# A change to a kernel

A Trainium2 kernel in raw Bass. Each change is traced through the code before it is run; then its result is given, and at the end why.

## The inputs

From the reference program:

~~~python
D_MODEL = 1024
BATCH = 1
SEQ = 256
DEPTH = 1
D_MIX = D_MODEL
N_MIXERS = 4
GROUP_W = D_MIX // N_MIXERS
CONF_KERNEL = 31
CONF_GROUPS = 4
GN_EPS = 1e-5
SCONV_KERNEL = 3
ATT_HEADS = 4
HEAD_DIM = GROUP_W // ATT_HEADS
MOBA_BLOCK = 256
MOBA_TOP_K = 3
Q_BLOCK = 128
LRU_BLOCKS = 4
LRU_BLOCK_W = GROUP_W // LRU_BLOCKS
LRU_CONV = 4
LRU_C = 8.0
D_FF = 4 * D_MODEL
RMS_EPS = 1e-6
CONF_COLS = 2 * GROUP_W
SC_COLS = 3 * GROUP_W
ATT_COLS = 3 * GROUP_W
LRU_COLS = 2 * GROUP_W
IN_COLS = CONF_COLS + SC_COLS + ATT_COLS + LRU_COLS
DEPTH_2 = 2
N_META = 16
N_A_LAYERS = DEPTH_2 // 2
N_B_LAYERS = DEPTH_2 - N_A_LAYERS
POOL_WINDOWS = (2, 4, 8, 16)
POOL_GROUP = D_MODEL // len(POOL_WINDOWS)
SB_HEADS = 16
SB_HEAD_DIM = D_MODEL // SB_HEADS
PEER_HEADS = 8
PEER_N_KEYS = 128
PEER_N_EXPERTS = PEER_N_KEYS * PEER_N_KEYS
PEER_TOPK = 16
PEER_QUERY_DIM = 256
PEER_HALF = PEER_QUERY_DIM // 2
PEER_CHUNK = 16
EPS = 1e-6
_drawn_inputs = setup_inputs
def setup_inputs(seed=0):
    out = dict(first_inputs(seed))
    for name, value in second_inputs(seed + 1).items():
        if name != "x":
            out[name + "_2"] = value
    return out
def setup_inputs(seed=0):
    import zlib
    import numpy as np
    out = dict(_drawn_inputs(seed))
    spreads = {}
    factors = {'conf_dw_b': 2.699,
     'conf_gn_b': 4.446,
     'lru_ba': 8.0,
     'lru_bx': 8.0,
     'norm_mix_2': 6.02,
     'norm_ffn_2': 3.685,
     'kv_norm_2': 6.039,
     'k_norm_2': 8.0,
     'q_norm_2': 8.0}
    for name, (base, spread) in spreads.items():
        noise = np.random.default_rng([zlib.crc32(name.encode()), seed]).standard_normal(out[name].shape)
        drawn = base * np.exp(spread * noise) if base else spread * noise
        out[name] = __import__('jax').numpy.asarray(drawn.astype(out[name].dtype))
    for name, factor in factors.items():
        out[name] = (out[name] * factor).astype(out[name].dtype)
    return out
~~~

## The kernel

This version passes the check below. Parts that the changes do not touch are left out, as marked.

~~~python
import math
from contextlib import ExitStack
import concourse.bass as bass
from concourse import mybir
F32, BF16 = mybir.dt.float32, mybir.dt.bfloat16
I32, U32 = mybir.dt.int32, mybir.dt.uint32
ALU = mybir.AluOpType
ACT = mybir.ActivationFunctionType
X = mybir.AxisListType.X
P = 128
BANK = 512
D = 1024
KD = D // P
T = 256
NT = T // P
META = 16
L = META + T
GW = 256
NC = GW // P
DFF = 4096
CHUNK = 512
FT = CHUNK // P
CONF_K, SC_K, LRU_K = 31, 3, 4
ATT_H, HD = 4, 64
LRU_C = 8.0
EPS, GN_EPS = 1e-6, 1e-5
PH, KEYS, TOPK = 8, 128, 16
EXPERTS = KEYS * KEYS
RING = 8
RING_W = 6
DEEP = 4
NEG = -1.0e30
MASKED = -3.0e38
POOL_GROUPS = 4
V_CONF = 0
V_SC = V_CONF + CONF_K * NC
V_LRUW = V_SC + SC_K * NC
V_DWB = V_LRUW + LRU_K * NC
V_GNG, V_GNB, V_LRUB, V_BA, V_BX, V_LAM = (V_DWB + NC * i for i in range(1, 7))
V_CHAN = V_LAM + NC
G_PREMIX, G_PREMLP, G_MIX0, G_KV, G_MIX1 = (V_CHAN + KD * i for i in range(5))
V_GAIN = 5 * KD
V_K = V_CHAN + V_GAIN
V_Q = V_K + 1
VECS = V_Q + 1
def program(nc, x, pre_mix_g, w_in, conf_dw_w, conf_dw_b, conf_gn_g, conf_gn_b, sconv_w, lru_conv_w,
# ... lines 47 to 50 left out
    with ctx:
        def sb(name, shape, dt=F32):
            return ctx.enter_context(nc.sbuf_tensor(name, shape, dt))
        named, count = {}, {}
        def S(name):
            if name not in named:
                named[name] = nc.alloc_semaphore(name=name)
                count[name] = 0
            return named[name]
# ... lines 60 to 69 left out
        W = 16912
        big = sb("big", [P, W + 16384])
        h = sb("residual", [P, 3, D])
        hn = sb("normed", [P, NT, D])
        ua = sb("ua", [P, 18 * 256])
        sc = sb("sc", [P, 17 * 256])
        gb = sb("gain_rows", [P, 2, D])
        vec = sb("vectors", [P, VECS])
# ... lines 78 to 110 left out
        ps = ctx.enter_context(nc.psum_tensor("ps", [P, 8 * BANK], F32))
        def bank(b, n=1):
            return ps[:, BANK * b:BANK * (b + n)]
        def cut(ap, lo, a, b):
            return ap[:, lo:lo + a * b].rearrange("p (a b) -> p a b", a=a)
        win = [cut(big, 4096 * c, KD, CHUNK) for c in range(5)]
        wout = cut(big, 5 * 4096, KD, D)
        tail = 28672
        alibi = cut(big, tail, ATT_H, 384)
        soft = cut(big, tail + 1536, ATT_H, 384)
        bd = big[:, tail + 3072:tail + 3584].rearrange("p (w c n) -> p w c n", w=2, c=NC)
        alibi_i = big[:, tail + 3584:tail + 3968].bitcast(I32)
        probs_t = cut(big, 0, ATT_H, 384)
        r_s, i_s, a_s, th_s, b_s = (cut(big, 1536 + 512 * i, NC, T) for i in range(5))
        sg, ub, uc, uq, uk, uv, gg, xc, gd = (cut(ua, 512 * i, NC, T) for i in range(9))
        zpad = cut(sc, 0, NC, CONF_K - 1 + T)
        spad = cut(sc, 572, NC, SC_K - 1 + T)
        xpad = cut(sc, 1088, NC, LRU_K - 1 + T)
        conv = cut(sc, 1606, NC, T)
        ht = cut(sc, 2118, KD, T)
        yt = hn[:, :, :].rearrange("p t (a n) -> p (t a) n", n=T)
        tmp = sc[:, 0:2048].rearrange("p (t n) -> p t n", t=NT)
        lam = [lam_s[:, NC * i:NC * (i + 1)] for i in range(6)]
        vrows = gb[:, 1, 0:P]
        grows = gb[:, 1, P:2 * P]
        w1b = [cut(big, 4096, KD, CHUNK), cut(big, 8192, KD, CHUNK)]
        w2b = [cut(big, 12288, FT, D), cut(big, 0, FT, D)]
        h2t = cut(ua, 0, KD, T)
        relu = cut(sc, 0, 2, T)
        act2 = cut(sc, 512, 4, T)
        KV0 = META + P
        keys_t0 = gb[:, :, :].rearrange("p a (j n) -> p (a j) n", n=KEYS)
        hnt = cut(big, 6144, KD, L)
        pooled = cut(big, 13312, KD, L)
        poolw = cut(big, 4096, 2 * POOL_GROUPS, GW)
        scale_row, ffn0_row = big[:, 12288:13312], big[:, 0:1024]
        ffn0_rows = big[:, 9344:10368]
        q_rows = [ua[:, 1024 + 256 * i:1280 + 256 * i] for i in range(2)]
        q_cols = [ua[:, 1536 + 256 * i:1792 + 256 * i] for i in range(2)]
        band, before = cut(ua, 2048, POOL_GROUPS, P), cut(ua, 2560, POOL_GROUPS, META)
        meta_before, meta_band = (cut(ua[0:META], 2624 + 64 * i, POOL_GROUPS, META) for i in range(2))
        hnm = ua[0:META, 2752:2752 + D]
        meta_t, meta_pooled = (cut(ua, 3776 + P * i, KD, META) for i in range(2))
        spread = ua[0:META, 4032:4032 + P]
        meta_poolw = hn[:, :, :].rearrange("p t (a n) -> p (t a) n", n=GW)
        meta_keys = hn[:, :, :].rearrange("p t (j n) -> p (t j) n", n=KEYS)
        meta_scale, meta_gain = gb[0:META, 0, :], sc[0:META, 1536:1536 + D]
        meta_rows = sc[0:META, 2560:2560 + D]
        meta_bank, meta_banks = bank(6), bank(6, 2)
        UP_BANKS = 2
        meta_q = sc[:, 3584:3584 + BANK]
        HEAD = P + META
        q_meta = cut(big, W + 2048, 2, PH * HEAD)
        meta_x, meta_sum = big[:, W + 4608:W + 4608 + D], big[:, W + 5632:W + 5632 + D]
        meta_ring = [big[:, W + 8192 + D * i:W + 8192 + D * (i + 1)] for i in range(RING)]
        scores = cut(sc, 0, 2 * PH + 1, 256)
        wq_peer = cut(big, W, KD, 2 * D)
        unseen, seen = big[:, 16512:16512 + L], big[:, 16784:16784 + P]
        ring_w = [big[:, W + D * i:W + D * (i + 1)] for i in range(RING_W)]
        kv_in = [cut(big, W + 6144, KD, META + P), cut(big, W + 6144, KD, P)]
        att_y = cut(big, W + 6144, KD, P)
        raw, sq, rows_n = (big[:, W + 7296 + D * i:W + 7296 + D * (i + 1)] for i in range(3))
        raw_m, kn_m = (big[0:HD, W + 10368 + BANK * i:W + 10368 + BANK * (i + 1)] for i in range(2))
        rows_m = big[0:META, W + 10368:W + 11392]
        Z = (META + P, L)
        tanh = [cut(big, W + 10368, 4, z) for z in Z]
        keep = [cut(big, W + 11456, 4, z + 1) for z in Z]
        wt = cut(big, W + 12548, 2, 4 * P)
        q_in = cut(big, W + 12548, KD, P)
# ... lines 180 to 182 left out
        v_meta = gb[0:META, 1, :]
        keys_t1 = cut(sc, 0, 2 * PH, KEYS)
        ring_at = [8320, 10368, 12416, 14464, 2048, 4096, 0]
        early_slot, late_slot = hn[:, :, :].rearrange("p t d -> p (t d)"), big[:, W + 14336:W + 16384]
        X_TILES = [(P, t, META + P * t) for t in range(NT)]
        META_TILE = (META, NT, 0)
        def normed(t):
            return (ffn0_rows, hn[:, 1, :])[t]
        def tile_banks(t):
            return bank(2 * t, 2)
        def act_squares(act, rows, t, tag, scratch):
            step(act, nc.scalar.activation(scratch[0:rows], h[0:rows, t, :], ACT.Square,
                                           accum_out=stats[0:rows, t:t + 1]), "act_order")
            act_root_mean(act, rows, t, tag)
# ... lines 197 to 202 left out
        def ffn0_transposes(pe, t):
            pe.wait_ge(S("ffn0_normed"), t + 1)
            for k in range(KD):
                last = nc.tensor.transpose(bank(4 * t + k // 4)[:, P * (k % 4):P * (k % 4 + 1)],
                                           normed(t)[:, P * k:P * (k + 1)], ident[:])
            last.then_inc(S("ffn0_t"), 1)
        def ffn0_transposes_out(dve, t):
            at = first_column(t)
            dve.wait_ge(S("ffn0_t"), t + 1)
            for j in range(2):
                nc.vector.tensor_copy(hnt[:, 4 * j:4 * j + 4, at:at + P], cut(bank(4 * t + j), 0, 4, P))\
                    .then_inc(S("ffn0_t_out"), 1)
        QUADS = 4
        TOK = P // QUADS
        def tile_units(layer, t):
            return [(layer, t, g, half) for g in range(QUADS) for half in range(2)]
        UNITS = tile_units(0, 0) + tile_units(0, 1) + tile_units(1, 0) + tile_units(1, 1)
        L0_UNITS = 16
        META_UNIT = len(UNITS)
        SPLIT, SLOTS = TOPK * L0_UNITS, TOPK * len(UNITS)
        SLOT_MOVES = 7 * TOPK
        def first_column(t):
            return META + P * t
        def opens_group(u):
            return u == 0 or UNITS[u][:3] != UNITS[u - 1][:3]
        def closes_group(u):
            return u + 1 == len(UNITS) or opens_group(u + 1)
        def group_of(u):
            return sum(opens_group(i) for i in range(u + 1)) - 1
# ... lines 232 to 239 left out
        def loaded(n):
            return S(f"pair{n % RING}_loaded{n // SPLIT}")
        def loads_of(n):
            return 16 * (n % SPLIT // RING + 1)
        rows_x = bank(2, 2)
        def ffn0_norm(dve, t):
            dve_inverse_rms(dve, t, P, t, "ffn0")
            step(dve, nc.vector.scalar_tensor_tensor(normed(t), h[:, t, :], stats[:, 9 + t:10 + t], ffn0_row,
                                                     ALU.mult, ALU.mult), "ffn0_normed")
        def queries_pe(pe, u):
            _, t, g, half = UNITS[u]
            at = first_column(t) + TOK * g
            if u >= 2:
                pe.wait_ge(S("q_rows_out"), u - 1)
            for k in range(KD):
                for j in range(QUADS):
                    cols = D * half + 256 * j
                    last = nc.tensor.matmul(bank(4 + u % 2)[TOK * j:TOK * (j + 1), 0:256], hnt[:, k, at:at + TOK],
                                            wq_peer[:, k, cols:cols + 256], start=(k == 0), stop=(k == KD - 1))
            last.then_inc(S("q_rows_done"), 1)
        def queries_act(act, u):
            act.wait_ge(S("q_rows_done"), u + 1)
            if u >= 2:
                act.wait_ge(S("q_t"), u - 1)
            nc.scalar.activation(q_rows[u % 2], bank(4 + u % 2)[:, 0:256], ACT.Copy).then_inc(S("q_rows_out"), 1)
        def query_columns_pe(pe, u):
            pe.wait_ge(S("q_rows_out"), u + 1)
            if u >= 1:
                pe.wait_ge(S("q_out"), u)
            for p in range(2):
                last = nc.tensor.transpose(bank(6)[:, P * p:P * (p + 1)], q_rows[u % 2][:, P * p:P * (p + 1)], ident[:])
            last.then_inc(S("q_t"), 1)
        def query_columns_act(act, u):
            act.wait_ge(S("q_t"), u + 1)
            if u >= 2:
                act.wait_ge(S("ffn0_scores_done"), u - 1)
            nc.scalar.activation(q_cols[u % 2], bank(6)[:, 0:256], ACT.Copy).then_inc(S("q_out"), 1)
        def scores0_pe(pe, u):
            half = UNITS[u][3]
            pe.wait_ge(S("q_out"), u + 1)
            if u >= 1:
                pe.wait_ge(S("ffn0_scores_out"), u)
            for j in range(QUADS):
                for p in range(2):
                    last = nc.tensor.matmul(bank(7)[TOK * j:TOK * (j + 1), P * p:P * (p + 1)],
                                            q_cols[u % 2][:, P * p + TOK * j:P * p + TOK * (j + 1)],
                                            keys_t0[:, 2 * (QUADS * half + j) + p, :], start=True, stop=True)
            last.then_inc(S("ffn0_scores_done"), 1)
        def scores0_act(act, u):
            act.wait_ge(S("ffn0_scores_done"), u + 1)
            nc.scalar.activation(scores[:, u, :], bank(7)[:, 0:256], ACT.Copy).then_inc(S("ffn0_scores_out"), 1)
        FIRST = 4
        def peer_head_pe(pe):
            pe.wait_ge(S("ffn0_t_out"), 2)
            pe.wait_ge(S("peer_wq0_loaded"), 32)
            queries_pe(pe, 0)
            query_columns_pe(pe, 0)
            pe.wait_ge(S("keys0_loaded"), 16)
            scores0_pe(pe, 0)
            queries_pe(pe, 1)
            query_columns_pe(pe, 1)
            scores0_pe(pe, 1)
            pe.wait_ge(S("h1"), 2)
            unit_rows(pe, 0)
            queries_pe(pe, 2)
            queries_pe(pe, 3)
            for u in range(2, FIRST):
                query_columns_pe(pe, u)
                scores0_pe(pe, u)
            ffn0_transposes(pe, 1)
        def peer_head_act(act):
            act.wait_ge(S("h1"), 1)
            act_squares(act, P, 0, "ffn0", ua[:, 0:D])
            queries_act(act, 0)
            query_columns_act(act, 0)
            scores0_act(act, 0)
            act.wait_ge(S("h1"), 2)
            act_squares(act, P, 1, "ffn0", sc[:, 1024:2048])
            queries_act(act, 1)
            query_columns_act(act, 1)
            scores0_act(act, 1)
            queries_act(act, 2)
            queries_act(act, 3)
            for u in range(2, FIRST):
                query_columns_act(act, u)
                scores0_act(act, u)
        def late_queries_pe(pe, x):
            u = FIRST + x
            if x == 0:
                pe.wait_ge(S("ffn0_t_out"), 4)
            if FIRST <= u - 2 < L0_UNITS:
                scores0_pe(pe, u - 2)
            if FIRST <= u - 1 < L0_UNITS:
                query_columns_pe(pe, u - 1)
            if u < L0_UNITS:
                queries_pe(pe, u)
        def late_queries_act(act, x):
            u = FIRST + x
            if FIRST <= u - 2 < L0_UNITS:
                scores0_act(act, u - 2)
            if FIRST <= u - 1 < L0_UNITS:
                query_columns_act(act, u - 1)
            if u < L0_UNITS:
                queries_act(act, u)
        META_SCORES = 16
        def score_slot(u):
            return u if u < L0_UNITS else META_SCORES if u == META_UNIT else PH + u % PH
        def scores_ready(dve, u):
            if u == META_UNIT:
                return
            if u < L0_UNITS:
                dve.wait_ge(S("ffn0_scores_out"), u + 1)
            else:
                _, t, _, half = UNITS[u]
                dve.wait_ge(S("f_scores_out"), 2 * t + half + 1)
        def route(dve, u, stage):
            v = nc.vector
            meta = u == META_UNIT
            at, layer = (0, 0) if meta else (u % DEEP, UNITS[u][0])
            row = 2.0 if meta else 1.0
            w0, w1, w2 = (work[:, i, :] for i in range(3))
            square = [P, TOPK, TOPK]
            def done(instruction):
                dve.drain()
            def top16(values, index, source, rest):
                done(v.max(values[:, 0:8], source))
                done(v.max_index(index[:, 0:8], values[:, 0:8], source))
                done(v.match_replace(rest, values[:, 0:8], source, MASKED))
                done(v.max(values[:, 8:16], rest))
                done(v.max_index(index[:, 8:16], values[:, 8:16], rest))
            if stage < 2:
                if stage == 0:
                    scores_ready(dve, u)
                part = slice(P * stage, P * (stage + 1))
                top16(half_v[:, stage, :], half_i[:, stage, :], scores[:, score_slot(u), part], w1[:, part])
            if stage == 2:
                v.tensor_scalar(half_f[:, 0, :], half_i[:, 0, :], row * KEYS, float(layer * EXPERTS),
                                ALU.mult, ALU.add)
                v.tensor_scalar(half_f[:, 1, :], half_i[:, 1, :], row, None, ALU.mult)
                sums = w2.rearrange("p (i j) -> p i j", i=TOPK)
                done(v.tensor_tensor(sums, half_v[:, 0, :].unsqueeze(2).broadcast_to(square),
                                     half_v[:, 1, :].unsqueeze(1).broadcast_to(square), ALU.add))
                top16(best[:, at, :], best_at[:], w2, w0)
            if stage == 3:
                v.tensor_scalar(neg_best[:, at:at + 1], best[:, at, 0:1], -1.0, None, ALU.mult)\
                    .then_inc(S("meta_best_ready" if meta else "best_ready"), 1)
                v.tensor_scalar(ints[:, 0, :], best_at[:].bitcast(I32), 4, None, ALU.logical_shift_right)
                done(v.tensor_scalar(ints[:, 1, :], best_at[:].bitcast(I32), TOPK - 1, None, ALU.bitwise_and))
                done(v.tensor_copy(pos_f[:], ints[:]))
                both = [P, 2 * TOPK, TOPK]
                flat = work[:, 0:2, :].rearrange("p w (i j) -> p (w i) j", i=TOPK)
                halves = work[:, 0:2, :].rearrange("p w (i j) -> p w i j", i=TOPK)
                done(v.tensor_tensor(flat, pos_f[:, :, :].rearrange("p w i -> p (w i)").unsqueeze(2).broadcast_to(both),
                                     iota16[:].unsqueeze(1).broadcast_to(both), ALU.is_equal))
                done(v.tensor_tensor(halves, halves, half_f[:, :, :].unsqueeze(2).broadcast_to([P, 2, TOPK, TOPK]), ALU.mult))
                done(v.tensor_reduce(picked[:, :, :].rearrange("p w i -> p (w i)"), flat, X, ALU.add))
                if meta:
                    done(v.tensor_tensor(expert[:, 0, :], picked[:, 0, :], picked[:, 1, :], ALU.add))
                    done(v.tensor_scalar(picked[:, 0, :], picked[:, 0, :], 1.0, None, ALU.add))
                    done(v.tensor_tensor(expert[:, 1, :], picked[:, 0, :], picked[:, 1, :], ALU.add)
                         .then_inc(S("meta_experts_ready"), 1))
                    return
                if u >= DEEP:
                    slots_done(dve, "v_used", TOPK * (u - DEEP + 1))
                done(v.tensor_tensor(expert[:, at, :], picked[:, 0, :], picked[:, 1, :], ALU.add)
                     .then_inc(S("experts_ready"), 1))
        EARLY = {(0, 0): (1, (2,)), (0, 1): (1, (3,)), (0, 2): (2, (0,)), (0, 3): (2, (1,)), (1, 0): (2, (2,)),
                 (1, 1): (2, (3,)), (1, 2): (3, (0, 1)), (1, 3): (3, (2,)), (2, 0): (3, (3,)), (2, 1): (4, (0, 1)),
                 (2, 2): (4, (2,)), (2, 3): (4, (3,))}
        LATE = {(15, 0): (16, (0, 1, 2)), (15, 1): (16, (3,)), (15, 3): (17, (0, 1)), (16, 0): (17, (2,)), (16, 1): (17, (3,)),
                (16, 2): (18, (0, 1)), (16, 3): (18, (2, 3)), (22, 3): (24, (0, 1)), (23, 0): (24, (2, 3)),
                (23, 2): (25, (0, 1)), (23, 3): (25, (2, 3))}
        def routes_at(dve, s, j):
            placed_by_hand = {u for u, _ in EARLY.values()} | {u for u, _ in LATE.values()}
            regular = (j,) if s + 2 < len(UNITS) and s + 2 not in placed_by_hand else ()
            u, stages = EARLY.get((s, j)) or LATE.get((s, j)) or (s + 2, regular)
            for stage in stages:
                route(dve, u, stage)
        def meta_gpsimd(pool):
            rows = peer_uv.rearrange("l e (w d) -> (l e w) d", w=2)
            for n in range(2 * TOPK):
                if n == 0:
                    pool.wait_ge(S("meta_experts_ready"), 1)
                if n >= RING:
                    pool.wait_ge(S("meta_row_used"), n - RING + 1)
                nc.gpsimd.indirect_dma_start(
                    out=meta_ring[n % RING], out_offset=None, in_=rows,
                    in_offset=bass.IndirectOffsetOnAxis(ap=expert[:, n // TOPK, n % TOPK:n % TOPK + 1], axis=0))\
                    .then_inc(S(f"meta_row{n % RING}_loaded"), 16)
        def peer_gpsimd(pool):
            rows = peer_uv.rearrange("l e d -> (l e) d")
            for n in range(SLOTS):
                if n % TOPK == 0:
                    pool.wait_ge(S("experts_ready"), n // TOPK + 1)
                if n == 6:
                    pool.wait_ge(S("ffn0_normed"), 2)
                if n == RING - 1:
                    pool.wait_ge(S("ffn0_t"), 2)
                if n == SLOT_MOVES + RING - 1:
                    pool.wait_ge(S("q_rows_done"), L0_UNITS)
                if n >= RING:
                    slots_done(pool, "v_used", n - RING + 1)
                nc.gpsimd.indirect_dma_start(
                    out=pair_row(n), out_offset=None, in_=rows,
                    in_offset=bass.IndirectOffsetOnAxis(ap=expert[:, n // TOPK % DEEP, n % TOPK:n % TOPK + 1], axis=0))\
                    .then_inc(loaded(n), 16)
        def unit_rows(pe, u):
            _, t, g, _ = UNITS[u]
            at = first_column(t) + TOK * g
            if u:
                slots_done(pe, "dots_done", TOPK * u)
            for k in range(KD):
                to = bank(2 + k // 4)[:, P * (k % 4):P * (k % 4 + 1)]
                for j in range(QUADS):
                    last = nc.tensor.matmul(to[TOK * j:TOK * (j + 1), :], hnt[:, k, at:at + TOK], ident[:],
                                            start=True, stop=True)
            last.then_inc(S("rows_ready"), 1)
        def slot_value(pe, n):
            u, k = n // TOPK, n % TOPK
            group = group_of(u)
            acc = bank(group % 2)
            opens, closes = opens_group(u), closes_group(u)
            if k == 0 and opens and group >= 2:
                pe.wait_ge(S("tile_out"), group - 1)
            slots_done(pe, "weights_ready", n + 1)
            for half in range(2):
                r = 2 * TOK * (k % 2) + TOK * half
                last = nc.tensor.matmul(acc[r:r + TOK, :], placed[:, n % RING, :],
# ... lines 468 to 485 left out
        def gates_of(dve, u):
            v = nc.vector
            at = u % DEEP
            dve.wait_ge(S("gates_exp"), u + 1)
            v.reciprocal(gate_sum[:, at:at + 1], gate_sum[:, at:at + 1])
            dve.drain()
            v.tensor_scalar(gate[:, at, :], gate[:, at, :], gate_sum[:, at:at + 1], None, ALU.mult)\
                .then_inc(S("gates_ready"), 1)
            if u >= 2:
                slots_done(dve, "weights_ready", TOPK * (u - 1))
        def slot_weight(act, n):
            a = nc.scalar
            u, k = n // TOPK, n % TOPK
            to = placed[:, n % RING, :]
            slots_done(act, "dots_done", n + 1)
            if n >= RING:
                slots_done(act, "v_used", n - RING + 1)
            a.activation(to, sel32[:], ACT.Gelu, scale=dots[:, u % 2, k:k + 1])
            if k == 0:
                act.wait_ge(S("gates_ready"), u + 1)
            act.drain()
            a.activation(to, to, ACT.Copy, scale=gate[:, u % DEEP, k:k + 1]).then_inc(S(f"weights_ready{UNITS[u][0]}"), 1)
        def add_group(dve, u):
            v = nc.vector
            _, t, g, _ = UNITS[u]
            group = group_of(u)
            slots_done(dve, "v_used", TOPK * (u + 1))
            for par in range(2):
                for half in range(2):
                    r = 2 * TOK * par + TOK * half
                    to = h[TOK * g:TOK * (g + 1), t, BANK * half:BANK * (half + 1)]
                    last = v.tensor_tensor(to, to, bank(group % 2)[r:r + TOK, :], ALU.add)
                dve.drain()
            last.then_inc(S("tile_out"), 1)
        def peer_vector(dve):
            v = nc.vector
            for stage in range(4):
                route(dve, 0, stage)
            ffn0_norm(dve, 1)
            for stage in range(2):
                route(dve, 1, stage)
            gates_of(dve, 0)
            ffn0_transposes_out(dve, 1)
            units = len(UNITS)
            for s in range(units):
                for j in range(4):
                    ahead = j == 0 and s > 0 and opens_group(s)
                    if ahead:
                        routes_at(dve, s, j)
                    dots_of(dve, s, range(4 * j, 4 * j + 4))
                    if j == 1 and s >= 1 and closes_group(s - 1):
                        add_group(dve, s - 1)
                    if not ahead:
                        routes_at(dve, s, j)
                    for t in range(NT):
                        attend_dve(dve, t, 4 * s + j - ATTEND[t])
                    if j == 3 and s + 1 < units:
                        gates_of(dve, s + 1)
            add_group(dve, units - 1)
        def peer_scalar(act):
            units = len(UNITS)
            gates_exp(act, 0)
            for s in range(units):
                for j in range(4):
                    x = 4 * s + j
                    for q in range(4):
                        slot_weight(act, 4 * x + q)
                        if q == 1:
                            late_queries_act(act, x)
                            for t in range(NT):
                                attend_act(act, t, x - ATTEND[t])
                        if q == 3:
                            for t in range(NT):
                                attend_y_act(act, t, x - ATTEND[t])
                        if (j, q) == (3, 0) and s + 1 < units:
                            gates_exp(act, s + 1)
        def peer_tensor(pe):
            units = len(UNITS)
            for s in range(units):
                for j in range(4):
                    x = 4 * s + j
                    late_queries_pe(pe, x)
                    for q in range(4):
                        for t in range(NT):
                            for piece in ((0, 1), (2, 3), (4,), ())[q]:
                                attend_pe(pe, t, x - ATTEND[t], piece)
                        if (j, q) == (3, 3) and s + 1 < units and opens_group(s + 1):
                            unit_rows(pe, s + 1)
                        slot_value(pe, 4 * x + q)
        ATTEND = (34, 66)
        AT_Q, AT_QT = 2, 5
        AT_K, AT_KT, AT_V = 4, 7, 6
        AT_LOOP = (9, 8)
        AFTER = 4
        CHUNKS = 48
        ONE = {"a_normed": 2, "a_t": 2, "a_inputs": 5, "a_raw": 2, "a_sums": 2, "a_roots": 2, "a_scaled": 2, "a_qt": 2,
# ... lines 582 to 584 left out
        C_Q, C_K, C_V, C_O, C_P = 0, 8, 16, 24, 32
        def share(at, i):
            return range(4 * (i - at), 4 * (i - at) + 4) if 0 <= i - at < 2 else range(0)
        def attend_tiles(t):
            return [X_TILES[0], META_TILE] if t == 0 else [X_TILES[1]]
        def product_done(engine, t, chunk):
            engine.wait_ge(S("w_used"), CHUNKS * t + chunk + KD)
# ... lines 592 to 968 left out
        with nc.Block(no_gpsimd_drain=True) as block:
            @block.sync
            def _(sp):
# ... lines 972 to 1002 left out
                for c in range(2):
                    sp.dma_start(w1b[c], w1_v[:, :, CHUNK * c:CHUNK * (c + 1)]).then_inc(S(f"w1_{c}_loaded"), 16)
                sp.dma_start(w2b[0], w2_v[:, 0:FT, :]).then_inc(S("w2_0_loaded"), 16)
                sp.wait_ge(S("vectors_t"), 1)
                sp.dma_start(gb[:, 1, :], post_mlp_g[0].partition_broadcast(P)).then_inc(S("gain1_loaded"), 16)
            @block.gpsimd
            def _(pool):
                g = nc.gpsimd
                def const(instruction):
                    step(pool, instruction, "constants_ready")
                const(g.memset(ident[:], 0.0))
                const(g.affine_select(out=ident[:], in_=ident[:], compare_op=ALU.not_equal, fill=1.0, base=0,
                                      pattern=[[-1, P]], channel_multiplier=1))
                const(g.memset(zpad[:, :, 0:CONF_K - 1], 0.0))
                const(g.memset(spad[:, :, 0:SC_K - 1], 0.0))
                const(g.memset(xpad[:, :, 0:LRU_K - 1], 0.0))
                const(g.memset(zeros[:], 0.0))
                const(g.memset(group_mean[:], 0.0))
                const(g.memset(bd, 0.0))
                for i in range(2):
                    const(g.memset(group_mean[HD * i:HD * (i + 1), HD * i:HD * (i + 1)], 1.0 / HD))
                const(g.iota(alibi_i[:, 0:P], [[-1, P]], base=0, channel_multiplier=1))
                const(g.iota(alibi_i[:, P:384], [[-1, T]], base=P, channel_multiplier=1))
                for a in range(ATT_H):
                    const(g.tensor_copy(alibi[:, a, :], alibi_i))
                    const(g.tensor_scalar(alibi[:, a, :], alibi[:, a, :], -(2.0 ** (-8.0 * (a + 1) / ATT_H)), None,
                                          ALU.mult))
                    for lo, n, base in ((0, P, 0), (P, T, P)):
                        const(g.affine_select(out=alibi[:, a, lo:lo + n], in_=alibi[:, a, lo:lo + n],
                                              compare_op=ALU.is_ge, fill=NEG, base=base, pattern=[[-1, n]],
                                              channel_multiplier=1))
                const(g.iota(ratio_i[:], [[1, META]], base=1, channel_multiplier=0))
                const(g.iota(iota16_i[:], [[1, TOPK]], base=0, channel_multiplier=0))
                const(g.memset(eps_col[:], EPS))
# ... lines 1037 to 1297 left out
                for t in range(NT):
                    pe.wait_ge(S("x1_normed"), t + 1)
                    for k in range(KD):
                        last = m.transpose(bank(4 + 2 * t + k // 4)[:, P * (k % 4):P * (k % 4 + 1)],
                                           hn[:, t, P * k:P * (k + 1)], ident[:])
                    last.then_inc(S("x1_t"), 1)
        forget({"gain0_loaded", "gain1_loaded", "meta_loaded", "w1_0_loaded", "w1_1_loaded", "w2_0_loaded", "h2_t", "dve_order"})
        CHUNKS_MLP, STEPS_MLP = DFF // CHUNK, DFF // P
        AWAKE = 16
        with nc.Block() as block:
            @block.sync
            def _(sp):
                w1_v = mlp_w1[0].rearrange("(k p) n -> p k n", p=P)
                w2_v = mlp_w2[0].rearrange("(f p) n -> p f n", p=P)
                wq_v = peer_wq[0].rearrange("(k p) n -> p k n", p=P)
                pool_v = pool_w[0].rearrange("g (k p) n -> p (g k) n", p=P)
                sp.dma_start(meta_poolw, pool_v).then_inc(S("meta_poolw_loaded"), 16)
                sp.dma_start(meta_scale, pool_scale[0].partition_broadcast(META)).then_inc(S("meta_gains_loaded"), 16)
                sp.dma_start(meta_gain, norm_ffn[0].partition_broadcast(META)).then_inc(S("meta_gains_loaded"), 16)
                sp.dma_start(w2b[1], w2_v[:, FT:2 * FT, :]).then_inc(S("w2_1_loaded"), 16)
                sp.dma_start(wq_peer, wq_v).then_inc(S("peer_wq0_loaded"), 16)
                sp.wait_ge(S("meta_mixed"), 1)
                sp.dma_start(meta_keys.rearrange("p j n -> p (j n)"), peer_keys[0]).then_inc(S("meta_keys_loaded"), 16)
                for c in range(2, CHUNKS_MLP):
                    b = c % 2
                    sp.wait_ge(S("up_done"), FT * (c - 1))
                    sp.dma_start(w1b[b], w1_v[:, :, CHUNK * c:CHUNK * (c + 1)]).then_inc(S(f"w1_{b}_loaded"), 16)
                    sp.wait_ge(S("down_done"), FT * c)
                    sp.dma_start(w2b[b], w2_v[:, FT * c:FT * (c + 1), :]).then_inc(S(f"w2_{b}_loaded"), 16)
                sp.wait_ge(S("meta_summed"), 1)
                sp.dma_start(wq_peer, wq_v).then_inc(S("peer_wq0_loaded"), 16)
                sp.wait_ge(S("up_done"), DFF // P - FT)
                sp.dma_start(poolw, pool_v).then_inc(S("pool_w_loaded"), 16)
                sp.wait_ge(S("down_done"), DFF // P)
                sp.dma_start(scale_row, pool_scale[0].partition_broadcast(P)).then_inc(S("scale_loaded"), 16)
                sp.wait_ge(S("down_done"), DFF // P + FT)
                sp.dma_start(ffn0_row, norm_ffn[0].partition_broadcast(P)).then_inc(S("ffn0_gain_loaded"), 16)
                sp.wait_ge(S("x2"), NT)
                sp.dma_start(gb[:, :, :].rearrange("p a n -> p (a n)"), peer_keys[0]).then_inc(S("keys0_loaded"), 16)
                sp.wait_ge(S("ffn0_scores_done"), L0_UNITS)
                sp.dma_start(gb[:, 0, :], norm_ffn[1].partition_broadcast(P)).then_inc(S("gain0_loaded"), 16)
                kv_v, p_v = w_kv.rearrange("(k p) n -> k p n", p=P), peer_wq[1].rearrange("(k p) n -> k p n", p=P)
                q_v, o_v = (w[0].rearrange("(k p) n -> k p n", p=P) for w in (w_q, w_o))
                for c in range(NT * CHUNKS):
                    n, k = c % CHUNKS // KD, c % KD
                    if c == RING_W:
                        sp.wait_ge(S("experts_ready"), PH)
                        sp.dma_start(sc[:, 0:2 * PH * KEYS], peer_keys[1]).then_inc(S("keys1_loaded"), 16)
                    if c >= RING_W:
                        sp.wait_ge(S("w_used"), c - RING_W + 1)
                    src = (q_v[k], kv_v[k, :, 0:D], kv_v[k, :, D:2 * D], o_v[k], p_v[k, :, 0:D], p_v[k, :, D:2 * D])[n]
                    sp.dma_start(ring_w[c % RING_W], src).then_inc(S(f"w{c % RING_W}_loaded"), 16)
                out_v = out[0].rearrange("(t p) d -> p t d", p=P)
                for t in range(NT):
                    for g in range(QUADS):
                        r = slice(TOK * g, TOK * (g + 1))
                        sp.wait_ge(S("tile_out"), QUADS * (NT + t) + g + 1)
                        sp.dma_start(out_v[r, t, :], h[r, t, :]).then_inc(S("out_stored"), 16)
                sp.wait_ge(S("out_stored"), 16 * NT * QUADS)
            @block.gpsimd
            def _(pool):
                g = nc.gpsimd
                def band_step(instruction):
                    step(pool, instruction, "bands_ready")
                def band_tables(tables):
                    for i in range(POOL_GROUPS):
                        w = 2 ** (i + 1)
                        for to, cols, own, apart in tables:
                            band_step(g.memset(to[:, i, :], 1.0 / w))
                            if own:
                                band_step(g.affine_select(out=to[:, i, :], in_=to[:, i, :], compare_op=ALU.is_ge, fill=0.0,
                                                          base=0, pattern=[[1, cols]], channel_multiplier=-1))
                            band_step(g.affine_select(out=to[:, i, :], in_=to[:, i, :], compare_op=ALU.is_ge, fill=0.0,
                                                      base=w - 1 - apart, pattern=[[-1, cols]], channel_multiplier=1))
                band_tables([(meta_band, META, True, 0)])
                band_tables([(band, P, True, 0), (before, META, False, P), (meta_before, META, False, META)])
                for i in range(POOL_GROUPS):
                    band_step(g.affine_select(out=band[:, i, :], in_=band[:, i, :], compare_op=ALU.not_equal,
                                              fill=2.0 ** -(i + 1) - 1.0, base=0, pattern=[[-1, P]], channel_multiplier=1))
                step(pool, g.memset(unseen, 0.0), "masks_ready")
                step(pool, g.affine_select(out=unseen[:, L - P:], in_=unseen[:, L - P:], compare_op=ALU.is_gt, fill=1.0,
                                           base=0, pattern=[[-1, P]], channel_multiplier=1), "masks_ready")
                step(pool, g.memset(seen, 1.0), "masks_ready")
                step(pool, g.affine_select(out=seen, in_=seen, compare_op=ALU.is_gt, fill=0.0,
                                           base=0, pattern=[[-1, P]], channel_multiplier=1), "masks_ready")
                step(pool, g.memset(half_col[:], 0.5), "masks_ready")
                pool.wait_ge(S("meta_q_done"), 1)
                g.memset(q_meta, 0.0).then_inc(S("q_meta_zeroed"), 1)
                meta_gpsimd(pool)
                peer_gpsimd(pool)
            @block.scalar
            def _(act):
                a = nc.scalar
                act.wait_ge(S("meta_loaded"), 16)
                act_squares(act, META, NT, "pool", ua[:, 2752:2752 + D])
                act.sem_inc(S("up_bank_free"), UP_BANKS)
                def meta_act(q):
                    if q == 4:
                        act.wait_ge(S("meta_h1"), 1)
                        act_squares(act, META, NT, "meta", sc[:, 3328:3328 + D])
                    if q == 12:
                        act.wait_ge(S("meta_x_done"), 1)
                        a.activation(meta_x, meta_banks, ACT.Copy).then_inc(S("meta_x"), 1)
                    if q == 13:
                        act.wait_ge(S("meta_best_ready"), 1)
                        a.activation(gate[:, 0, :], best[:, 0, :], ACT.Exp, bias=neg_best[:, 0:1],
                                     accum_out=gate_sum[:, 0:1]).then_inc(S("meta_exp"), 1)
                    if q == 19:
                        act.wait_ge(S("meta_row_used"), TOPK)
                        a.activation(weight[:], dots[:, 0, :], ACT.Gelu).then_inc(S("meta_gelu"), 1)
                    if q == 20:
                        step(act, a.activation(stats[:, 5:6], eps_col[:], ACT.Sqrt), "act_order")
                for q in range(STEPS_MLP):
                    act.wait_ge(S("up_done"), q + 1)
                    a.activation(relu[:, q % 2, :], bank(4 + q % UP_BANKS)[:, 0:T], ACT.Relu).then_inc(S("up_bank_free"), 1)
                    act.drain()
                    act.wait_ge(S("down_done"), q + 1)
                    a.activation(act2[:, q % FT, :], relu[:, q % 2, :], ACT.Square).then_inc(S("hidden_ready"), 1)
                    act.drain()
                    meta_act(q)
                act.wait_ge(S("mlp_done"), 1)
                for t in range(NT):
                    step(act, a.activation(sc[:, 3072:3072 + D], bank(2 * t, 2), ACT.Square, accum_out=stats[:, t:t + 1]),
                         "act_order")
                    act_root_mean(act, P, t, "m")
                for t in range(NT):
                    act.wait_ge(S("x2"), t + 1)
                    act_squares(act, P, t, "pool", ua[:, 0:D])
                peer_head_act(act)
                peer_scalar(act)
            @block.vector
            def _(dve):
                v = nc.vector
                step(dve, v.tensor_copy(iota16[:], iota16_i[:]), "dve_order")
# ... lines 1432 to 1434 left out
                step(dve, v.tensor_copy(ratio[:, 0, :], ratio_i[:]), "dve_order")
# ... lines 1436 to 1443 left out
                step(dve, v.tensor_tensor(meta_band, meta_band, ratio[0:META], ALU.mult), "dve_order")
# ... lines 1445 to 1447 left out
                def pool_norm(n, rows, t, to):
                    dve_inverse_rms(dve, n, rows, t, "pool")
                    step(dve, v.tensor_scalar(to, h[0:rows, t, :], stats[0:rows, 9 + t:10 + t], None, ALU.mult), "pool_normed")
                def scaled(t):
# ... lines 1452 to 1456 left out
                def pooled_out(t, j):
# ... lines 1458 to 1460 left out
                    v.tensor_tensor(pooled[:, 4 * j:4 * j + 4, at:at + P], cut(bank(6 + j), 0, 4, P), gain, ALU.mult)\
                        .then_inc(S("pooled"), 1)
                def add_mixed(t):
                    dve.wait_ge(S("mixed"), t + 1)
                    step(dve, v.tensor_tensor(tmp[:, t, :], tile_banks(t), scale_row, ALU.mult), "dve_order")
                    step(dve, v.tensor_tensor(h[:, t, :], h[:, t, :], tmp[:, t, :], ALU.add), "h1")
                meta_h = h[0:META, NT, :]
                pool_norm(0, META, NT, hnm)
# ... lines 1469 to 1473 left out
                step(dve, v.tensor_tensor(meta_rows, meta_banks[0:META], meta_scale, ALU.mult), "dve_order")
# ... lines 1475 to 1501 left out
                dve.wait_ge(S("meta_exp"), 1)
                step(dve, v.reciprocal(gate_sum[:, 0:1], gate_sum[:, 0:1]), "dve_order")
                step(dve, v.tensor_scalar(gate[:, 0, :], gate[:, 0, :], gate_sum[:, 0:1], None, ALU.mult), "dve_order")
                dve.wait_ge(S("meta_gelu"), 1)
                step(dve, v.tensor_tensor(weight[:], weight[:], gate[:, 0, :], ALU.mult), "dve_order")
                for k in range(TOPK):
                    n = TOPK + k
                    dve.wait_ge(S(f"meta_row{n % RING}_loaded"), 16 * (n // RING + 1))
                    row, scale = meta_ring[n % RING], weight[:, k:k + 1]
                    if k:
                        dve.wait_ge(S("meta_row_used"), n)
                        last = v.scalar_tensor_tensor(meta_sum, row, scale, meta_sum, ALU.mult, ALU.add)
                    else:
                        last = v.tensor_scalar(meta_sum, row, scale, None, ALU.mult)
                    last.then_inc(S("meta_row_used"), 1)
                dve.wait_ge(S("meta_summed"), 1)
                step(dve, v.tensor_tensor(meta_h, meta_h, meta_banks[0:META], ALU.add), "meta_out")
                dve.wait_ge(S("gain1_loaded"), 16)
                scaled(0)
                added(0)
                scaled(1)
                pool_norm(1, P, 0, hn[:, 0, :])
                added(1)
                pooled_out(0, 0)
                pool_norm(2, P, 1, hn[:, 1, :])
                pooled_out(0, 1)
                dve.wait_ge(S("scale_loaded"), 16)
                add_mixed(0)
                pooled_out(1, 0)
                pooled_out(1, 1)
                dve.wait_ge(S("ffn0_gain_loaded"), 16)
                ffn0_norm(dve, 0)
                ffn0_transposes_out(dve, 0)
                add_mixed(1)
                peer_vector(dve)
            @block.tensor
            def _(pe):
                m = nc.tensor
                def seed(b, start):
                    return m.matmul(cut(bank(b), 0, 4, P), zeros[:], zeros[:].unsqueeze(1).broadcast_to([P, 4, P]),
                                    start=start, stop=not start)
                for b in range(4):
                    last = seed(b, True)
                last.then_inc(S("down_done"), FT)
                pe.wait_ge(S("h2_t"), 4)
                def up(q):
                    c = q // FT
                    if q % FT == 0:
                        pe.wait_ge(S(f"w1_{c % 2}_loaded"), 16 * (c // 2 + 1))
                    pe.wait_ge(S("up_bank_free"), q + 1)
                    for k in range(KD):
                        last = m.matmul(bank(4 + q % UP_BANKS)[:, 0:T], w1b[c % 2][:, k, P * (q % FT):P * (q % FT + 1)],
                                        h2t[:, k, :], start=(k == 0), stop=(k == KD - 1))
                    last.then_inc(S("up_done"), 1)
                def down(q):
                    c = q // FT
                    if q % FT == 0:
                        pe.wait_ge(S(f"w2_{c % 2}_loaded"), 16 * (c // 2 + 1))
                    pe.wait_ge(S("hidden_ready"), q + 1)
                    for t in range(NT):
                        for half in range(2):
                            last = m.matmul(bank(2 * t + half), act2[:, q % FT, P * t:P * (t + 1)],
                                            w2b[c % 2][:, q % FT, BANK * half:BANK * (half + 1)],
                                            start=False, stop=False)
                    last.then_inc(S("down_done"), 1)
                def meta_pe(q):
                    if q == 1:
                        pe.wait_ge(S("meta_band_ready"), 1)
# ... lines 1570 to 1635 left out
                def pool_sums(t):
                    for k in range(KD):
                        cols = slice(P * k, P * (k + 1))
                        to = bank(6 + k // 4)[:, P * (k % 4):P * (k % 4 + 1)]
                        last = m.matmul(to, hn[:, t, cols], band[:, k // 2, :], start=(t > 0), stop=(t == 0 and k % 4 == 3))
                        if t:
                            last = m.matmul(to[:, 0:META], hn[:, 0, cols], before[:, k // 2, :], start=False, stop=True)
                        if k == 3:
                            last.then_inc(S("pool_done"), 1)
                    last.then_inc(S("pool_done"), 1)
                def pool_products(t):
                    at = first_column(t)
                    for g in range(POOL_GROUPS):
                        pe.wait_ge(S("pooled"), 2 * t + g // 2 + 1)
                        for k in range(2):
                            last = m.matmul(tile_banks(t)[:, GW * g:GW * (g + 1)], pooled[:, 2 * g + k, at:at + P],
                                            poolw[:, 2 * g + k, :], start=(k == 0), stop=(k == 1))
                    last.then_inc(S("mixed"), 1)
                pe.wait_ge(S("bands_ready"), 11 * POOL_GROUPS)
                pe.wait_ge(S("meta_out"), 1)
                for b in range(6, 8):
                    seed(b, True)
                pool_meta()
                for _ in range(AWAKE):
                    m.matmul(cut(bank(4), 0, 4, P), zeros[:], zeros[:].unsqueeze(1).broadcast_to([P, 4, P]),
                             start=True, stop=True)
                pe.wait_ge(S("pool_normed"), 2)
                pool_sums(0)
                pe.wait_ge(S("pool_w_loaded"), 16)
                pool_products(0)
                pe.wait_ge(S("pool_normed"), 3)
                pool_sums(1)
                ffn0_transposes(pe, 0)
                pool_products(1)
                peer_head_pe(pe)
                peer_tensor(pe)
_INS = ["x", "pre_mix_g", "w_in", "conf_dw_w", "conf_dw_b", "conf_gn_g", "conf_gn_b", "sconv_w", "lru_conv_w",
        "lru_conv_b", "lru_wa", "lru_ba", "lru_wx", "lru_bx", "lru_lam", "w_out", "post_mix_g", "pre_mlp_g", "mlp_w1",
        "mlp_w2", "post_mlp_g", "meta_tokens_2", "norm_mix_2", "norm_ffn_2", "pool_w_2", "pool_scale_2", "kv_norm_2",
        "w_kv_2", "k_norm_2", "w_q_2", "q_norm_2", "w_o_2", "peer_wq_2", "peer_keys_2", "peer_uv_2"]
def kernel(**inputs):
    import numpy as np
    import concourse.bacc as bacc
    from concourse.bass_utils import run_bass_kernel_spmd
    nc = bacc.Bacc("TRN2", target_bir_lowering=False, num_devices=1)
    arrays, args = {}, []
    for name in _INS:
        if name == "peer_uv_2":
            a = np.concatenate([np.asarray(inputs["peer_u_2"]), np.asarray(inputs["peer_v_2"])], axis=2)
        else:
            a = np.asarray(inputs[name])
        if name == "peer_keys_2":
            a = a.transpose(0, 4, 1, 2, 3).reshape(a.shape[0], P, 2 * PH * KEYS)
        a = np.ascontiguousarray(a)
        arrays[f"in_{name}"] = a
        args.append(nc.dram_tensor(f"in_{name}", a.shape, mybir.dt.from_np(a.dtype), kind="ExternalInput").ap())
    args.append(nc.dram_tensor("out", (1, T, D), F32, kind="ExternalOutput").ap())
    program(nc, *args)
    return run_bass_kernel_spmd(nc, [arrays], core_ids=[0]).results[0]["out"]
~~~

## The check

Each version is built for the chip and then run in the instruction-level simulator with its race detector on. The run must end, and the outputs must be finite and agree with the reference within bounds. A version can fail by a data race, a semaphore race, a deadlock, NaN or inf, wrong values, a read of memory that it has not written, or a refusal by the build. The simulator fills memory that was never written with NaN and refuses most reads of bytes that still belong to an earlier tile. The race detector takes semaphore waits and drains, with what follows from them, as order. Queue order serves between TensorE's matmuls and transposes, except in the row-tile case below; on another engine it does not order a compute instruction's write after an earlier compute instruction's read, whatever the distance. It also counts as data races, when nothing orders them, two engines on one PSUM bank and 32-partition quadrant, reads included; two matmuls from different row tiles of one tiling mode into one bank and quadrant; and two Pool instructions in which different Q7 cores both read or both write the same 16 partitions, the cores being counted from each operand's start partition. A wait on an engine's compute instruction covers its earlier compute instructions. Most reads of SBUF or PSUM bytes last written under another tensor's name are refused, padding included.

## Change 1, to the kernel above

~~~diff
--- before.py
+++ after.py
@@ -289,23 +289,24 @@
             act.wait_ge(S("ffn0_scores_done"), u + 1)
             nc.scalar.activation(scores[:, u, :], bank(7)[:, 0:256], ACT.Copy).then_inc(S("ffn0_scores_out"), 1)
         FIRST = 4
-        def peer_head_pe(pe):
+        def peer_head_pe(pe, other_tile):
             pe.wait_ge(S("ffn0_t_out"), 2)
             pe.wait_ge(S("peer_wq0_loaded"), 32)
             queries_pe(pe, 0)
             query_columns_pe(pe, 0)
             pe.wait_ge(S("keys0_loaded"), 16)
             scores0_pe(pe, 0)
+            other_tile()
             queries_pe(pe, 1)
             query_columns_pe(pe, 1)
             scores0_pe(pe, 1)
-            pe.wait_ge(S("h1"), 2)
-            unit_rows(pe, 0)
             queries_pe(pe, 2)
             queries_pe(pe, 3)
             for u in range(2, FIRST):
                 query_columns_pe(pe, u)
                 scores0_pe(pe, u)
+            pe.wait_ge(S("h1"), 2)
+            unit_rows(pe, 0)
             ffn0_transposes(pe, 1)
         def peer_head_act(act):
             act.wait_ge(S("h1"), 1)
@@ -313,13 +314,13 @@
             queries_act(act, 0)
             query_columns_act(act, 0)
             scores0_act(act, 0)
-            act.wait_ge(S("h1"), 2)
-            act_squares(act, P, 1, "ffn0", sc[:, 1024:2048])
             queries_act(act, 1)
             query_columns_act(act, 1)
             scores0_act(act, 1)
             queries_act(act, 2)
             queries_act(act, 3)
+            act.wait_ge(S("h1"), 2)
+            act_squares(act, P, 1, "ffn0", sc[:, 1024:2048])
             for u in range(2, FIRST):
                 query_columns_act(act, u)
                 scores0_act(act, u)
@@ -517,14 +518,15 @@
                     last = v.tensor_tensor(to, to, bank(group % 2)[r:r + TOK, :], ALU.add)
                 dve.drain()
             last.then_inc(S("tile_out"), 1)
-        def peer_vector(dve):
+        def peer_vector(dve, other_tile):
             v = nc.vector
             for stage in range(4):
                 route(dve, 0, stage)
-            ffn0_norm(dve, 1)
+            other_tile()
             for stage in range(2):
                 route(dve, 1, stage)
             gates_of(dve, 0)
+            ffn0_norm(dve, 1)
             ffn0_transposes_out(dve, 1)
             units = len(UNITS)
             for s in range(units):
@@ -1532,8 +1534,7 @@
                 dve.wait_ge(S("ffn0_gain_loaded"), 16)
                 ffn0_norm(dve, 0)
                 ffn0_transposes_out(dve, 0)
-                add_mixed(1)
-                peer_vector(dve)
+                peer_vector(dve, lambda: add_mixed(1))
             @block.tensor
             def _(pe):
                 m = nc.tensor
@@ -1666,8 +1667,7 @@
                 pe.wait_ge(S("pool_normed"), 3)
                 pool_sums(1)
                 ffn0_transposes(pe, 0)
-                pool_products(1)
-                peer_head_pe(pe)
+                peer_head_pe(pe, lambda: pool_products(1))
                 peer_tensor(pe)
 _INS = ["x", "pre_mix_g", "w_in", "conf_dw_w", "conf_dw_b", "conf_gn_g", "conf_gn_b", "sconv_w", "lru_conv_w",
         "lru_conv_b", "lru_wa", "lru_ba", "lru_wx", "lru_bx", "lru_lam", "w_out", "post_mix_g", "pre_mlp_g", "mlp_w1",
~~~

### Trace

1. Hunks in order.
 - `peer_head_pe` takes `other_tile`, called after `scores0_pe(pe, 0)`. `wait_ge(S("h1"), 2)` and `unit_rows(pe, 0)` (banks 2, 3) move behind units 2 and 3.
 - `peer_head_act`: the `h1` >= 2 wait and the tile 1 `act_squares` (scratch `sc[:, 1024:2048]`) move behind `queries_act(act, 3)`.
 - `peer_vector`: `other_tile()` follows all four stages of `route(dve, 0, ...)`. `ffn0_norm(dve, 1)` moves behind `gates_of(dve, 0)`.
 - Vector block: `add_mixed(1)` becomes that callback.
 - Tensor block: `pool_products(1)` becomes the PE callback. It reads `pooled` and `poolw`, writes banks 2 and 3, and increments `mixed`.

2. PE banks. `pool_products(1)` writes `tile_banks(1)` = banks 2, 3. The new neighbours write bank 4 (query 0), bank 6 (columns 0) and bank 7 (scores 0). Could these hit banks 6/7 while `pooled_out(1, j)` still reads them? PE has passed `wait_ge(S("ffn0_t_out"), 2)`. Those increments come from DVE instructions after both `pooled_out(1, ...)` calls, so the wait covers the reads. This closes.
 `unit_rows` rewrites banks 2, 3 after `h1` >= 2, which `add_mixed(1)` signals after its bank read. Closed too.

3. Is there a wait cycle? DVE `route(0)` needs `ffn0_scores_out` >= 1. That comes from ACT after PE `scores0_pe(0)`, which precedes the callback. DVE `add_mixed(1)` then waits `mixed` >= 2; PE gives it after its `pooled` waits (up to 4), already satisfied by DVE. `route(1)` needs `ffn0_scores_out` 2, which does not need `h1` 2.
 `gates_of(0)` waits `gates_exp` 1, issued by ACT after `peer_head_act`. That needs `h1` 2 (given) and scores of units 2 and 3, which PE issues before its own `h1` wait. `ffn0_norm(1)` follows, then `ffn0_transposes(pe, 1)`. No cycle appears.

4. Scratch in `sc`. `tmp[:, 1, :]` is columns 1024..2047. Score units 0 to 3 occupy 0..1023, and unit 4 starts at 1024 but is copied later on ACT than the squares. The square scratch follows `h1` 2, hence the last read of `tmp[:, 1, :]`. The order between the ACT squares and the later copy of unit 4 passes through `act_root_mean`, `ffn0_norm(1)`, the transposes and `ffn0_t_out` 4; part of that is left out, but the printed chain serves.

5. The Pool queue. `peer_gpsimd` starts its gathers on `pool.wait_ge(S("experts_ready"), n // TOPK + 1)`, so n = 0..15 need value 1. That increment is the last instruction of `route(dve, 0, 3)`. Formerly DVE ran `add_mixed(1)` before it, so value 1 implied that `mixed` had reached 2 and `scale_row` had been read. Now route 0 comes first. What do the gathers write?
 `ring_at = [8320, 10368, 12416, 14464, 2048, 4096, 0]`, each a row of 2048 floats in `big`; `pair_row` is left out. The printed waits fit the list: n == 6 waits `ffn0_normed` 2, matching slot 0..2047 over `ffn0_row`, and n == 7 waits `ffn0_t` 2, matching `early_slot` in `hn`.
 
6. Overlaps by number:
 - n = 1: 10368..12415 covers `scale_row` columns 12288..12415.
 - n = 2: 12416..14463 covers the rest of `scale_row` (to 13311) and `pooled` from 13312.
 - n = 3: 14464..16511 covers `pooled` up to 15487.
 - n = 5: 4096..6143 is exactly `poolw` (8 x 256).
 All still live: `pool_products(1)` reads `pooled[:, 2g+k, 144:272]` and `poolw`; `add_mixed(1)` reads `scale_row`.

7. Does anything else order these? For n = 1..5 the waits at n == 6, n == RING - 1, and n >= RING do not apply. `experts_ready` 1 covers DVE work up to route 0, including `ffn0_t_out` 2 and ACT's score copy of unit 0. Those cover PE only through `scores0_pe(0)`; `pool_products(1)` is issued after that. DVE's read of `scale_row` stands after the increment on its own queue. The indirect DMA is not held by either reader, so neither read is ordered before the writes.

8. Slot 0 (8320..10367) overlaps `ffn0_rows`, whose transposes are done under `ffn0_t_out` 2. `hnt` ends at 8320. These do not add a fault.

9. Weighing. Banks, scratch and waits hold. The lost edge is tile 1's mix before `experts_ready` 1: gathers 1, 2, 3 and 5 write under `pooled`, `poolw` and `scale_row` with nothing ordering them. PE probably finishes its products well before route 0 ends, but the DVE read of `scale_row` surely follows the release of the gathers. Values may also spoil, yet the race detector should report first. The forecast is a data race, resting on `ring_at` being what `pair_row` uses.

Verdict before the run: it fails with a data race (chance of passing: 5 in 100).

### Result

The version failed with a data race.

~~~text
RaceCondition: Single-core race (core 0)
WRITE(big) without proper synchronization with prior op READ(big) which is DVE instruction #312, but this WRITE is only synchronized with DVE instructions through #311. The current op is SDMA packets on SWDGE queue 0 (qPoolDynamic) engines 0,1,2,3,4,5,6,7,8,9,10,11,12,13,14,15 (#33 on engine 0).
Prior Instruction I-7055 : DVE TensorTensor wait:S[mixed]>=2 out=[dt.float32@sc_set+1024:[[4352, 128], [1, 1024]]] in=[dt.float32@ps_set+1024:[[4096, 128], [1, 1024]], dt.float32@big_set+12288:[[33296, 128], [1, 1024]]] op=AluOpType.mult  update:S[dve_order]++1
Current Instruction I-1385 :  PL DMACopy out=[dt.float32@big_set+10368:[[33296, 128], [1, 2048]]] in=[dt.float32@in_peer_uv_2_set:[[2048, 32768], [1, 2048]], dt.uint32@expert_set+1:[[64, 128], [1, 1]], R[Pool_last_index_1383]] queue=qPoolDynamic mode=Copy oob_is_err=True cce_op=AluOpType.bypass single_packet=False ant_dge_precooked=False  update:S[pair1_loaded0]+=16
~~~

## Trying a fix

Steps 5 to 7 found this. The current DMACopy at `big` column 10368, signalling `pair1_loaded0`, is gather n = 1; the prior I-7055 (DVE #312) is `add_mixed(1)` reading `scale_row` at 12288. Gathers after n = 0 need order behind that read and `pool_products(1)`; `h1` >= 2 supplies both.

~~~diff
--- before.py
+++ after.py
@@ -433,4 +433,6 @@
                 if n % TOPK == 0:
                     pool.wait_ge(S("experts_ready"), n // TOPK + 1)
+                if n == 1:
+                    pool.wait_ge(S("h1"), 2)
                 if n == 6:
                     pool.wait_ge(S("ffn0_normed"), 2)
~~~

`h1` 2 follows DVE's `scale_row` read and its `mixed` 2 wait, which covers PE's reads of `pooled` and `poolw`; all later gathers stand behind it on Pool. Slot 0 ends at 10368, before `scale_row`, so n = 0 may stay free. No gather is needed to reach `h1` 2, hence no wait cycle. The remaining risk is another moved order resting on left-out helpers, which the first race may have hidden. Chance of passing: 88 in 100.

The patched version passed the check.

The passing run confirms that the `n == 1` wait closes the reported race; the patched version was not run on a chip. The patch cures: the wait adds real order and the moved mix stays, but gathers 1 to 5 no longer overlap tile 1's mix. "Gathers after n = 0 need order" is too wide: slot 4, 2048..4095, meets none of the three live buffers, though gather 4 queues behind 1 to 3 anyway.

## Why change 1 failed

The deciding rule is that a DMA's write must be ordered after another engine's earlier read of the same bytes; it comes from the message. The Trainium skill's architecture overview likewise calls unsynchronised access to the same memory a real hazard. Before the change, `add_mixed(1)` stood ahead of `peer_vector`, so `experts_ready` 1 covered its read. A chip could overwrite the scale columns before or during the read (not run).

The trace in hindsight. Steps 5 to 7 decided it: they found the release moved ahead of the tile 1 mix, then the overlap of gather 1 with `scale_row`. The buffer ranges recount: `pooled` is 13312..15487, `poolw` 4096..6143, and `hnt` ends before 8320.

Steps 5 and 6 rested on the left-out `pair_row` using `ring_at`; the message's destination of 2048 columns and its semaphore settle that for gather 1. The overlaps of gathers 2, 3 and 5 with `pooled` and `poolw` are not reported by the message; in the patched version the `h1` wait orders them too, since `add_mixed(1)` first waits for `mixed` 2. Step 3 leans partly on the left-out `gates_exp`.

To carry over. When work is moved behind an instruction whose semaphore releases DMA writes, list every buffer that work reads or writes and compare its columns with each destination the release opens before a wait that covers the moved work.
